# A change to a kernel

A Trainium2 kernel in raw Bass for eight cores. Each change is traced through the code before it is run; then its result is given, and at the end why.

## The inputs

From the reference program:

~~~python
D_MODEL = 1024
BATCH = 8
SEQ = 2048
DEPTH = 4
DEC_BATCH = 128
DEC_SEQ = 8
PAST_LEN = 16384
PAGE_SIZE = 128
E_MIX = 2 * D_MODEL
HEAD_DIM = 128
W_A = 6 * HEAD_DIM
W_B = 4 * HEAD_DIM
W_C = E_MIX - W_A - W_B
N_HEADS_A = W_A // HEAD_DIM
CHUNK = 128
POOL_WINDOWS = (2, 4, 8, 16)
N_POOL_GROUPS = len(POOL_WINDOWS)
POOL_GW = W_B // N_POOL_GROUPS
POOL_BUF = max(POOL_WINDOWS) - 1
CONV_W = 3
CONV_BUF = CONV_W - 1
EPS = 1e-6
IN_WIDTHS = (W_A, W_A, W_A, W_B, W_B, W_C, W_C, W_C, W_C)
IN_TOTAL = sum(IN_WIDTHS)
IN_SPLITS = tuple(int(s) for s in np.cumsum(IN_WIDTHS)[:-1])
kernel_name = "hymba_style_gmlp_pool_shortconv_decode_step"
def setup_inputs(seed: int = 0) -> dict:
    key = jax.random.key(seed)
    ks = jax.random.split(key, 16)
    f = jnp.float32
    nrm = lambda k, s: jax.random.normal(k, s, dtype=f)
    return {
        "x_prompt": nrm(ks[0], (BATCH, SEQ, D_MODEL)),
        "x_sample": nrm(ks[1], (DEC_BATCH, DEC_SEQ, D_MODEL)),
        "state_pool": nrm(ks[2], (DEPTH, DEC_BATCH, POOL_BUF, W_B)),
        "state_conv": nrm(ks[3], (DEPTH, DEC_BATCH, CONV_BUF, W_C)) * 0.5,
        "pre_norm_g": 1.0 + 0.05 * nrm(ks[4], (DEPTH, D_MODEL)),
        "w_in": nrm(ks[5], (DEPTH, D_MODEL, IN_TOTAL)) * D_MODEL ** -0.5,
        "v_norm_g": 1.0 + 0.05 * nrm(ks[6], (DEPTH, W_A)),
        "w_spatial": nrm(ks[7], (DEPTH, N_HEADS_A, CHUNK, CHUNK)) * CHUNK ** -0.5,
        "b_spatial": 1.0 + 0.1 * nrm(ks[8], (DEPTH, N_HEADS_A, CHUNK)),
        "w_pool_group": nrm(ks[9], (DEPTH, N_POOL_GROUPS, POOL_GW, POOL_GW)) * POOL_GW ** -0.5,
        "pool_scale": 1.0 + 0.1 * nrm(ks[10], (DEPTH, W_B)),
        "conv_w": nrm(ks[11], (DEPTH, CONV_W, W_C)) * CONV_W ** -0.5,
        "w_out": nrm(ks[12], (DEPTH, E_MIX, D_MODEL)) * E_MIX ** -0.5,
        "post_norm_g": 1.0 + 0.05 * nrm(ks[13], (DEPTH, D_MODEL)),
    }
~~~

## The kernel

This version passes the check below. Parts that the changes do not touch are left out, as marked.

~~~python
import numpy as np
from contextlib import ExitStack
import concourse.bass as bass
import concourse.mybir as mybir
from concourse.bass_utils import run_bass_kernel_spmd
F32 = mybir.dt.float32
BF16 = mybir.dt.bfloat16
AF = mybir.ActivationFunctionType
ALU = mybir.AluOpType
DEPTH = 4
D = 1024
SEQ = 2048
# ... lines 13 to 15 left out
WA, WB, WC = 768, 512, 768
# ... lines 17 to 21 left out
NT = 17
NTOK = NT * 128
CHUNKS = [(0, 512), (512, 512), (1024, 512), (1536, 512), (2048, 128)]
# ... lines 25 to 27 left out
NAR = 12
NHB = 3
NSTAT = 16
PW = 16 + 512
CW = 2 + 1024
def tile_columns():
    cols = []
    for h in range(6):
        cols += [("za", h, OFF_ZA + h * 128), ("u", h, OFF_U + h * 128)]
    for c in range(6):
        cols += [("cg", c, OFF_CG + c * 128), ("xc", c, OFF_XC + c * 128),
                 ("zc", c, OFF_ZC + c * 128), ("bg", c, OFF_BG + c * 128)]
    for gi in GI_ORDER:
        cols += [("p", gi, OFF_P + gi * 128), ("zb", gi, OFF_ZB + gi * 128)]
    return cols
# ... lines 43 to 57 left out
def plan_first():
# ... lines 59 to 67 left out
    for j in range(NT):
# ... lines 69 to 84 left out
        if j < KOUT:
# ... lines 86 to 88 left out
            last = ("mk", j, 7)
        else:
            pre = ("mk", KOUT - 1, 7) if j == KOUT else ("mm", j - 1)
            step(("mm", j), {"PE": 2.6}, [ready] + old + [(pre, 0.0)], j + 1.0, land_w[7])
            last = ("mm", j)
        step(("vs", j), {"ACT": 1.0}, [(last, 0.1)], j + 1.2)
        step(("vr", j), {"POOL": 1.1}, [(("vs", j), 0.0)], j + 1.2)
        step(("vn", j), {"DVE": 1.02}, [(("vr", j), 0.1)], j + 1.3)
    while steps:
        best = None
        for name, (engs, deps, lead, t0) in steps.items():
            if any(d in steps for d, _ in deps):
                continue
            if name[0] == "sq" and name[1] and ("sq", name[1] - 1) in steps:
                continue
# ... lines 104 to 139 left out
def emit(q, fn, reads=(), writes=(), dsem=None, extra=()):
    deps = {}
    def add(tok):
# ... lines 143 to 150 left out
    for r in reads:
        add(r.w)
    for w in writes:
        add(w.w)
        for tok in w.r.values():
            add(tok)
    for tok in extra:
        add(tok)
    for k, (s, v) in deps.items():
        if q.is_pe and s is q.sem:
            continue
        if q.waited.get(k, 0) >= v:
            continue
# ... lines 164 to 182 left out
def build_nc():
    nc = bass.Bass("TRN2", target_bir_lowering=False, dynamic_dma_scratch_size=8192)
    def din(name, shape):
        return nc.dram_tensor(name, list(shape), F32, kind="ExternalInput").ap()
    def dout(name, shape):
        return nc.dram_tensor(name, list(shape), F32, kind="ExternalOutput").ap()
    x_in = din("x_in", [NT, 128, D])
    sp_in = din("sp_in", [DEPTH, 128, 4 * SB * 23])
    sc_in = din("sc_in", [DEPTH, 128, 6 * SB * 10])
    rows0 = din("rows0", [1, D + WA])
    pre_g = din("pre_g", [DEPTH, 128, D])
    post_g = din("post_g", [DEPTH, 128, D])
# ... lines 195 to 203 left out
    w_out = din("w_out", [DEPTH, 2048, D])
    cstb_d = din("cstb", [128, 256])
    fac_d = din("fac", [128, 64])
    y_o = dout("y_o", [NT, 128, D])
# ... lines 208 to 212 left out
    x_mid = nc.dram_tensor("x_mid", [NT, 128, D], F32, kind="Internal").ap()
    with ExitStack() as es:
        E = es.enter_context
        def sb(name, shape, dt):
            return E(nc.sbuf_tensor("sb_" + name, list(shape), dt))
        PE = Q(nc.tensor, E(nc.semaphore("s_pe")), is_pe=True)
        ACT = Q(nc.scalar, E(nc.semaphore("s_act")))
        DVE = Q(nc.vector, E(nc.semaphore("s_dve")))
# ... lines 221 to 227 left out
        ps = E(nc.psum_tensor("ps", [128, 4096], F32))
        bank_res = [Res() for _ in range(8)]
# ... lines 230 to 234 left out
        stats = sb("stats", [128, NSTAT], F32)
# ... lines 236 to 240 left out
        pre_bc = sb("pre_bc", [128, D], F32)
        post_bc = sb("post_bc", [128, D], F32)
        vb_bc = sb("vb_bc", [128, WA], F32)
        samp_sb = sb("samp", [128, 1536], F32)
        samp = samp_sb[:, 0:4 * SB * 23]
        pcx = sb("pcx", [128, max(2 * PW, CW)], F32)
        hbuf = sb("hbuf", [128, NHB, D], BF16)
        hT = sb("hT", [128, 8, NTOK], BF16)
        mix = sb("mix", [128, 16, NTOK], BF16)
        wout = sb("wout", [128, 16, D], BF16)
        tex = sb("tex", [128, 8, 512], BF16)
        ring = sb("ring", [128, NSLOT * 1024], BF16)
        ar = sb("ar", [128, NAR, 512], F32)
# ... lines 254 to 258 left out
        R = {n: Res() for n in (
            "cstb", "fac", "neghalf", "pscale", "convw", "wmt", "bdt", "wpg", "pre", "post", "vb",
# ... lines 261 to 263 left out
        R_hT = [Res() for _ in range(NT)]
        R_mix = [[Res() for _ in range(NCH)] for _ in range(16)]
        R_vn = [Res() for _ in range(NT)]
        R_ar = [Res() for _ in range(NAR)]
        R_stat = [Res() for _ in range(NSTAT)]
        R_xd = [Res() for _ in range(NT)]
# ... lines 270 to 274 left out
        d_c = {n: mk_dsem("d_" + n) for n in (
            "cstb", "fac", "pscale", "convw", "wmt", "bdt", "wpg", "pre", "post", "vb", "samp")}
# ... lines 277 to 280 left out
        d_hT = [mk_dsem(f"d_hT{j}") for j in range(NT)]
        d_xst = [mk_dsem(f"d_x{j}") for j in range(NT)]
        d_out = mk_dsem("d_out", True)
        st = {"bank": 0, "ar": 0, "stat": 0, "lo": 0, "lay": 0}
        def alloc_banks(n=1):
            p = st["bank"]
# ... lines 287 to 290 left out
            st["bank"] = p + n
            return p
        def alloc_ar(n=1):
            p = st["ar"]
            if p + n > NAR or p < st["lo"]:
                p = st["lo"]
            st["ar"] = p + n
# ... lines 298 to 302 left out
        def bank(b, n=512):
            return ps[:, 512 * b:512 * b + n]
# ... lines 305 to 357 left out
        def act(out, in_, func, reads, writes, scale=1.0, accum=None, extra=()):
            kw = {}
            if accum is not None:
                kw["accum_out"] = accum
            return emit(ACT, lambda a: a.activation(out=out, in_=in_, func=func, scale=scale, **kw),
                        reads=reads, writes=writes, extra=extra)
        def tt(out, in0, in1, op, reads, writes):
            return emit(DVE, lambda v: v.tensor_tensor(out=out, in0=in0, in1=in1, op=op),
                        reads=reads, writes=writes)
        def stt(out, in0, scalar, in1, op0, op1, reads, writes):
            return emit(DVE, lambda v: v.scalar_tensor_tensor(out=out, in0=in0, scalar=scalar, in1=in1,
                                                              op0=op0, op1=op1),
                        reads=reads, writes=writes)
        def sp_dma(out, in_, reads, writes, dsem):
            return emit(SP, lambda s_: s_.dma_start(out=out, in_=in_), reads=reads, writes=writes, dsem=dsem)
        def pool_dma(out, in_, writes, dsem):
            return emit(POOL, lambda g: g.dma_start(out=out, in_=in_), writes=writes, dsem=dsem)
        def rstd(si):
            col = stats[:, si:si + 1]
            emit(POOL, lambda g: g.tensor_scalar(out=col, in0=col, scalar1=EPS, scalar2=None, op0=ALU.add),
                 reads=[R_stat[si]], writes=[R_stat[si]])
            emit(POOL, lambda g: g.tensor_tensor(out=col, in0=col, in1=neghalf[:], op=ALU.pow),
                 reads=[R_stat[si], R["neghalf"]], writes=[R_stat[si]])
            return col
        def mm8(b, wa, c0, n):
            def f(pe):
                for k in range(8):
                    ins = pe.matmul(bank(b, n), lhsT=wa.ap[:, k, :], rhs=hT[:, k, c0:c0 + n],
                                    start=(k == 0), stop=(k == 7))
                return ins
            emit(PE, f, reads=[R_hT[c0 // 128 + i] for i in range(n // 128)] + wa.res, writes=[bank_res[b]])
# ... lines 389 to 391 left out
        def seq(j):
            return (j + 1) % NT
        def load_x(l, j):
            p = (seq(j) % 4) * 2
            src = x_in[j] if l == 0 else x_mid[j]
            ap = ar[:, p:p + 2, :].rearrange("p a b -> p (a b)")
            xbufs[j] = (ap, [R_ar[p], R_ar[p + 1]])
            sp_dma(ap, src, [R_xd[j]], [R_ar[p], R_ar[p + 1]], d_ar[p])
        def load_x0(j, after=()):
            s = j % XSLOTS
            if s < 4:
                ap, rr, ds = ar[:, 2 * s:2 * s + 2, :].rearrange("p a b -> p (a b)"), [R_ar[2 * s], R_ar[2 * s + 1]], d_ar[2 * s]
            else:
                k = s - 4
                ap, rr, ds = wout_f[:, k * D:(k + 1) * D], [R_wout[2 * k], R_wout[2 * k + 1]], d_x0[k]
# ... lines 407 to 410 left out
        def norm_sq(j, junk, rj):
            x, rx = xap(j)
            si = alloc_stat()
            act(junk, x, AF.Square, reads=rx, writes=[rj, R_stat[si]],
                scale=float(D) ** -0.5, accum=stats[:, si:si + 1])
            return si
        def norm_h(j, si, hb):
            x, rx = xap(j)
            stt(hbuf[:, hb, :], x, stats[:, si:si + 1], pre_bc[:], ALU.mult, ALU.mult,
                reads=rx + [R_stat[si], R["pre"]], writes=[R_hb[hb]])
        def pe_transpose(j, b):
            hb = j % NHB
            pt = ps[:, 512 * b:512 * b + 512].bitcast(BF16)
# ... lines 424 to 428 left out
        def evac_transpose(j, b, q):
            src = ps[:, 512 * b:512 * b + 512].bitcast(BF16).rearrange("p (k t) -> p k t", k=8)
            dst = hT[:, :, j * 128:(j + 1) * 128]
            if q is ACT:
                act(dst, src, AF.Copy, reads=[bank_res[b]], writes=[R_hT[j]])
# ... lines 434 to 438 left out
        def v_mm(l, j, b, ks=None):
            wv = W[l]["v"]
            br = [bank_res[b], bank_res[b + 1]]
            def vmm(pe, ks=range(8)):
                for k in ks:
                    for (c0, n, bo) in ((0, 512, 0), (512, 256, 1)):
                        ins = pe.matmul(ps[:, 512 * (b + bo):512 * (b + bo) + n],
                                        lhsT=hT[:, k, j * 128:(j + 1) * 128], rhs=wv.ap[:, k, c0:c0 + n],
                                        start=(k == 0), stop=(k == 7))
                return ins
            if j == 0 or ks:
                for k in ks or range(8):
                    emit(PE, lambda pe: vmm(pe, (k,)), reads=[R_hT[j], wv.kres[k]], writes=br)
            else:
                emit(PE, lambda pe: vmm(pe, range(8)), reads=[R_hT[j]] + wv.kres, writes=br)
        def v_sq(j, b, junk=None):
            si = alloc_stat()
            ju = 8 + j % 2
            ja, rj = junk or (ar[:, ju, :].bitcast(BF16)[:, 0:WA], R_ar[ju])
            act(ja, ps[:, 512 * b:512 * b + WA], AF.Square,
                reads=[bank_res[b], bank_res[b + 1]], writes=[rj, R_stat[si]],
                scale=float(WA) ** -0.5, accum=stats[:, si:si + 1])
            return si
        def v_ev(l, j, b, si):
            br = [bank_res[b], bank_res[b + 1]]
            vps = ps[:, 512 * b:512 * b + WA]
            rs = stats[:, si:si + 1]
            ex = toks_of(mixc_res) if j == 0 else []
            if j == NT - 1:
                sv = 10
                sap = ar[:, sv:sv + 2, :].rearrange("p a b -> p (a b)")[:, 0:WA]
                stt(sap, vps, rs, vb_bc[:], ALU.mult, ALU.mult,
                    reads=br + [R_stat[si], R["vb"]], writes=[R_ar[sv], R_ar[sv + 1]])
                sp_dma(vs_o[l], sap, [R_ar[sv], R_ar[sv + 1]], [], d_out)
                emit(DVE, lambda v: v.tensor_copy(vn[:, j, :], sap), reads=[R_ar[sv], R_ar[sv + 1]],
                     writes=[R_vn[j]])
            else:
                emit(DVE, lambda v: v.scalar_tensor_tensor(out=vn[:, j, :], in0=vps, scalar=rs, in1=vb_bc[:],
                                                           op0=ALU.mult, op1=ALU.mult),
                     reads=br + [R_stat[si], R["vb"]], writes=[R_vn[j]], extra=ex)
        def v_job(l, j):
            b = alloc_banks(2)
            v_mm(l, j, b)
            si = v_sq(j, b)
            rstd(si)
            v_ev(l, j, b, si)
# ... lines 485 to 489 left out
        def load_vb(src):
            sp_dma(vb_bc[:], src, [], [R["vb"]], d_c["vb"])
# ... lines 492 to 496 left out
        def mask_small():
            m = cstb[:, 1, :].unsqueeze(1).to_broadcast([128, 6, 128])
            tt(wmt[:], wmt[:], m, ALU.mult, [R["wmt"], R["cstb"]], [R["wmt"]])
            tt(bdt[:], bdt[:], m, ALU.mult, [R["bdt"], R["cstb"]], [R["bdt"]])
# ... lines 501 to 506 left out
        SETS = ((0, 1, 2), (5, 3, 4))
# ... lines 508 to 511 left out
        def t_in(q, i):
            (B11, r11), (B12, r12) = hblk(0, 2 * q), hblk(0, 2 * q + 1)
            (B21, r21), (B22, r22) = hblk(1, 2 * q), hblk(1, 2 * q + 1)
            T3, T2, T1, T4 = Tin[4 - 4 * q:8 - 4 * q]
            out, a, b_, op = ((T3, (B22, r22), (B12, r12), ALU.subtract), (T2, T3, (B11, r11), ALU.add),
                              (T1, (B22, r22), T2, ALU.subtract), (T4, (B21, r21), T2, ALU.subtract))[i]
            tt(out[0], a[0], b_[0], op, a[1] + b_[1], out[1])
        class Pair:
            def __init__(self, w1, w2):
# ... lines 521 to 525 left out
                self.S = []
                for _ in range(3):
# ... lines 528 to 535 left out
                    self.S.append((ap, [R_S[k]], ex))
                (s1, r1, e1), (s2, r2, e2), (s4, r4, e4) = self.S
# ... lines 538 to 540 left out
                t(s1, A21[0], A22[0], ALU.add, w2.res, r1, e1)
                t(s2, s1, A11[0], ALU.subtract, r1 + w1.res, r2, e2)
                t(s4, A12[0], s2, ALU.subtract, r2 + w1.res, r4, e4)
# ... lines 544 to 547 left out
        def prod4(lhs, lres, rhs, b, first):
            def f(pe):
                for k in range(4):
                    ins = pe.matmul(bank(b), lhsT=lhs[:, k, :], rhs=rhs[0][:, k, :], start=(first and k == 0),
# ... lines 552 to 558 left out
        def wino_flush():
            for name in ("a", "p4", "b", "u", "m", "c", "z"):
# ... lines 561 to 565 left out
        def unit(p, q, c11, c12, nxt, ex):
            X, Z, Y = SETS[un["set"]]
            un["set"] ^= 1
            T3, T2, T1, T4 = Tin[4 - 4 * q:8 - 4 * q]
            B11, B21, B22 = hblk(0, 2 * q), hblk(1, 2 * q), hblk(1, 2 * q + 1)
            (s1, r1, _), (s2, r2, _), (s4, r4, _) = p.S
            at = lambda name: [g() for g in ex.get(name, [])]
            at("0")
            p5, u1, v = alloc_ar(), alloc_ar(), alloc_ar()
            prod4(p.A11[0], p.A11[1], B11, X, True)
            act(bank(Y), bank(X), AF.Copy, reads=[bank_res[X]], writes=[bank_res[Y]])
            prod4(s1, r1, T1, Z, True)
            act(ar[:, p5, :], bank(Z), AF.Copy, reads=[bank_res[Z]], writes=[R_ar[p5]])
            at("1")
            hook("a")
            hook("p4")
            at("2")
            hook("b")
            prod4(s2, r2, T2, Y, False)
            act(ar[:, u1, :], bank(Y), AF.Copy, reads=[bank_res[Y]], writes=[R_ar[u1]])
            hook("u")
            at("3")
            prod4(s4, r4, B22, Z, False)
            tt(ar[:, u1, :], bank(Z), ar[:, u1, :], ALU.add, [bank_res[Z], R_ar[u1]], [R_ar[u1]])
            hook("m")
            at("4")
            prod4(p.A12[0], p.A12[1], B21, X, False)
            c11(bank(X), bank_res[X])
            hook("c")
            at("5")
            prod4(p.A21[0], [p.r3] + p.w2.res, T3, Y, False)
            act(ar[:, v, :], bank(Y), AF.Copy, reads=[bank_res[Y]], writes=[R_ar[v]])
            c12(ar[:, u1, :], R_ar[u1])
# ... lines 599 to 601 left out
            def m22():
                tt(ar[:, v, :], ar[:, v, :], ar[:, p5, :], ALU.add, [R_ar[v], R_ar[p5]], [R_ar[v]])
                return ar[:, v, :], R_ar[v]
            d = nxt(m22, (bank(Y), bank_res[Y]))
            d["p4"] = [lambda: prod4(p.A22[0], p.A22[1], T4, Y, False)]
            pend.append(d)
        def sx(i):
            return samp_sb[:, 960 + 128 * i:1088 + 128 * i]
        def copy_to_ar(ap, r, func):
            k = alloc_ar()
            act(ar[:, k, :], ap, func, reads=[r], writes=[R_ar[k]])
            return ar[:, k, :], R_ar[k]
# ... lines 614 to 616 left out
        def a_unit(l, h, q, p, prep, work=()):
            bb = post_bc[:, h * 128:(h + 1) * 128]
            so, ga = {}, {}
            def spatial(ci):
                c0, n = CHUNKS[ci]
                nj, j0 = n // 128, c0 // 128
                wsrc = wmt if ci < 4 else bdt
                b = spare()
                def f(pe):
                    for jj in range(nj):
                        ins = pe.matmul(ps[:, 512 * b + jj * 128:512 * b + (jj + 1) * 128],
# ... lines 628 to 632 left out
            def bias(ci, b):
                c0, n = CHUNKS[ci]
                nj = n // 128
                if ci < 4:
                    k = alloc_ar()
                    o, ro = ar[:, k, 0:n], R_ar[k]
                    bia = bb.unsqueeze(1).to_broadcast([128, nj, 128])
                    tt(o.rearrange("p (n t) -> p n t", t=128), bank(b, n).rearrange("p (n t) -> p n t", t=128),
                       bia, ALU.add, [bank_res[b], R["post"]], [ro])
                else:
                    o, ro = sx(2), R_sx[2]
                    bia = bb[:, 0:ST].unsqueeze(1).to_broadcast([128, SB, ST])
                    tt(s16(o), s16(bank(b, n)), bia, ALU.add, [bank_res[b], R["post"]], [ro])
                so[ci] = (o, ro)
            def s_za():
                b = spare()
                mm8(b, p.w1, *n4)
                act(sx(0), bank(b, 128), AF.Silu, reads=[bank_res[b]], writes=[R_sx[0]])
            def s_u():
# ... lines 652 to 654 left out
                tt(sx(1), bank(b, 128), sx(0), ALU.mult, [bank_res[b], R_sx[0]], [R_sx[1]])
            def s_fin():
                bias(4, spatial(4))
                tt(mix[:, h, 2048:2176], so[4][0], sx(1), ALU.mult, [so[4][1], R_sx[1]], [R_mix[h][4]])
# ... lines 659 to 663 left out
            def gate(i, ap, r):
                g, rg = ga[i]
                tt(g, ap, g, ALU.mult, [r, rg], [rg])
            def final(i):
                ci = 2 * q + i
                c0, n = CHUNKS[ci]
                tt(mix[:, h, c0:c0 + n], so[ci][0], ga[i][0], ALU.mult, [so[ci][1], ga[i][1]], [R_mix[h][ci]])
# ... lines 671 to 689 left out
        def a_stage(l, p, work=()):
            got = {0: p}
            st["ar"] = 0
# ... lines 693 to 706 left out
        def c_pairs(l, c, q, pa, pb, prep_a, prep_b, vn_t):
            lc = l * 6 + c
            cw = convw[:, lc * 3:lc * 3 + 3]
            X = csmp[:, c]
            rs = [R["samp"]]
            cg, xs, ys, gs = {}, {}, {}, {}
            def tap0(taps, yv, rd, ry):
                emit(ACT, lambda a_: a_.activation(out=yv, in_=taps[0], func=AF.Copy, scale=cw[:, 0:1]),
                     reads=list(rd) + [R["convw"]], writes=[ry])
            def tap(t_, taps, yv, rd, ry):
                stt(yv, taps[t_], cw[:, t_:t_ + 1], yv, ALU.mult, ALU.add, list(rd) + [R["convw"], ry], [ry])
            def staps():
                return [X[:, :, i:i + 8] for i in range(3)], s16(sx(1)), rs, R_sx[1]
            def s_cg():
                b = spare()
                mm8(b, pa.w1, *n4)
                act(sx(0), bank(b, 128), AF.Copy, reads=[bank_res[b]], writes=[R_sx[0]])
            def s_xc():
# ... lines 725 to 727 left out
                tt(X[:, :, 2:10], s16(bank(b, 128)), s16(sx(0)), ALU.mult, [bank_res[b], R_sx[0]], rs)
            def s_zc():
                b = spare()
                mm8(b, pb.w1, *n4)
                act(sx(2), bank(b, 128), AF.Silu, reads=[bank_res[b]], writes=[R_sx[2]])
            def s_bg():
# ... lines 734 to 736 left out
                tt(sx(2), bank(b, 128), sx(2), ALU.mult, [bank_res[b], R_sx[2]], [R_sx[2]])
                emit(DVE, lambda v: v.tensor_tensor(out=mix[:, 10 + c, 2048:2176], in0=sx(1), in1=sx(2), op=ALU.mult),
                     reads=[R_sx[1], R_sx[2]], writes=[R_mix[10 + c][4]], extra=vn_t)
            def cg1(ap, r):
                cg[0] = copy_to_ar(ap, r, AF.Copy)
            def cg2(ap, r):
                cg[1] = (ap, r)
            def cx1(m22):
# ... lines 745 to 750 left out
                tt(cxb[:, 514:1026], ap, cg[1][0], ALU.mult, [r, cg[1][1]], [R_pc[1]])
            def cx0(ap, r):
                tt(cxb[:, 2:514], ap, cg[0][0], ALU.mult, [r, cg[0][1]], [R_pc[0]])
            def ptaps(i):
                if i not in ys:
                    ys[i] = alloc_ar()
                return [cxb[:, i * 512 + t_:i * 512 + t_ + 512] for t_ in range(3)], ar[:, ys[i], :], \
                    (R_pc if i else R_pc[0:1]), R_ar[ys[i]]
# ... lines 759 to 765 left out
            def gate(i, ap, r):
                g, rg = gs[i]
                tt(g, ap, g, ALU.mult, [r, rg], [rg])
            def final(i):
                ci = 2 * q + i
                c0, n = CHUNKS[ci]
                g, rg = gs[i]
                y, ry = ar[:, ys[i], :], R_ar[ys[i]]
                emit(DVE, lambda v: v.tensor_tensor(out=mix[:, 10 + c, c0:c0 + n], in0=y, in1=g, op=ALU.mult),
# ... lines 775 to 795 left out
        def c_stage(l, pr):
            vn_t = toks_of(R_vn)
            for c in range(6):
# ... lines 799 to 806 left out
                if c == 5:
                    sp_dma(nsc_s[l], samp[:, 0:6 * SB * 10], [R["samp"]], [], d_out)
                    sp_dma(samp, sp_in[l], [], [R["samp"]] + R_sx, d_c["samp"])
                c_pairs(l, c, 1, pa, pb, [lambda: prep(1)], [], vn_t)
                pr = got
        def b_stage(l):
# ... lines 813 to 818 left out
            st["ar"] = 0
            st["bank"] = 7
            job = None
            for gi in GI_ORDER:
                order = (0, 1, 2, 3, 4) if gi else (4, 0, 1, 2, 3)
                if gi == 0:
                    st["lo"] = 4
                    load_x(l, NT - 1)
# ... lines 827 to 829 left out
                for ci in order:
                    c0, n = CHUNKS[ci]
                    b = alloc_banks()
                    mm8(b, wp, c0, n)
# ... lines 834 to 837 left out
                    dd = mix[:, 6 + gi, c0:c0 + n]
                    if ci < 4:
                        cur = pbuf[ci % 2]
                        rc = [R_pc[ci % 2]]
                        if ci == 0:
                            emit(DVE, lambda v: v.memset(cur[:, 0:16], 0.0), writes=rc)
                        else:
                            prv = pbuf[(ci - 1) % 2]
                            act(cur[:, 0:16], prv[:, 512:528], AF.Copy, reads=[R_pc[(ci - 1) % 2]], writes=rc)
                        act(cur[:, 16:528], bank(b), AF.Copy, reads=[bank_res[b]], writes=rc)
                        if gi == 0:
                            if ci == 0:
                                act(cur[:, 15:16], cur[:, 16:17], AF.Copy, reads=rc, writes=rc)
                            tt(dd, cur[:, 15:527], cur[:, 16:528], ALU.subtract, rc, [R_mix[6 + gi][ci]])
                        else:
                            s = alloc_ar()
                            S = ar[:, s, :]
                            ini = 0.0 if ci == 0 else ar[:, prevS[0], 511:512]
                            rds = rc + ([] if ci == 0 else [R_ar[prevS[0]]])
                            emit(DVE, lambda v: v.tensor_tensor_scan(
                                out=S, data0=cur[:, 16:528], data1=cur[:, 16 - w:528 - w], initial=ini,
                                op0=ALU.add, op1=ALU.subtract), reads=rds, writes=[R_ar[s]])
                            if ci == 0:
                                tt(S[:, 0:16], S[:, 0:16], fac[:, gi, :], ALU.mult, [R_ar[s], R["fac"]], [R_ar[s]])
                            stt(dd, cur[:, 16:528], float(-w), S, ALU.mult, ALU.add, rc + [R_ar[s]],
                                [R_mix[6 + gi][ci]])
                            prevS[0] = s
                        if ci == 3:
                            act(stp[:, gi, :], cur[:, 528 - HB:528], AF.Copy, reads=rc, writes=[R["stp"]])
                    else:
                        P = psmp[:, gi]
                        rs = [R["samp"]]
                        act(P[:, :, HB:23], s16(bank(b, n)), AF.Copy, reads=[bank_res[b]], writes=rs)
                        d3 = s16(dd)
                        if gi == 0:
                            tt(d3, P[:, :, HB - 1:22], P[:, :, HB:23], ALU.subtract, rs, [R_mix[6 + gi][ci]])
                        else:
                            src, rsrc, lead, step = P, rs, HB, 1
                            while step < w:
# ... lines 877 to 879 left out
                                o = ar[:, q, 0:SB * ln].rearrange("p (s k) -> p s k", k=ln)
                                tot = ln + step
                                base = src.shape[2] - tot
                                tt(o, src[:, :, base + step:base + tot], src[:, :, base:base + ln], ALU.add,
                                   rsrc, [R_ar[q]])
                                src, rsrc, step = o, [R_ar[q]], step * 2
                            stt(d3, P[:, :, HB:23], float(-w), src, ALU.mult, ALU.add, rs + rsrc,
# ... lines 887 to 889 left out
                for ci in order:
                    c0, n = CHUNKS[ci]
                    b = alloc_banks()
                    mm8(b, wz, c0, n)
                    gz = alloc_ar()
                    act(ar[:, gz, 0:n], bank(b, n), AF.Silu, reads=[bank_res[b]], writes=[R_ar[gz]])
                    flush()
                    def group(gi=gi, ci=ci, c0=c0, n=n, gz=gz):
                        b = alloc_banks()
                        dd = mix[:, 6 + gi, c0:c0 + n]
                        rm = R_mix[6 + gi][ci]
                        emit(PE, lambda pe: pe.matmul(bank(b, n), lhsT=wpg[:, gi, :], rhs=dd, start=True, stop=True),
                             reads=[rm, R["wpg"]], writes=[bank_res[b]])
                        stt(dd, bank(b, n), pscale[:, l * 4 + gi:l * 4 + gi + 1], ar[:, gz, 0:n], ALU.mult, ALU.mult,
                            reads=[bank_res[b], R_ar[gz], R["pscale"]], writes=[rm])
                    late[0] = group
                    if gi == 0 and ci == 1:
                        job.s_job(0)
                if gi == 3:
                    slots_a = wp.slots + wz.slots
                    for k in range(8):
                        wout_piece(l, k)
                elif gi == 2:
                    slots_a += wp.slots + wz.slots
                    for k in range(8, 16):
                        wout_piece(l, k)
                elif gi == 1:
                    slots_b = wp.slots + wz.slots
                    slots_b += need(W[l][("p", 0)]).slots + need(W[l][("zb", 0)]).slots
                    job = Out(l, slots_a, slots_b)
                    job.t3()
                release(wp)
                release(wz)
            flush()
            st["lo"] = 0
            job.t1()
            sp_dma(nsp_p[l], stp[:].rearrange("p a b -> p (a b)"), [R["stp"]], [], d_out)
            sp_dma(nsp_s[l], samp, [R["samp"]], [], d_out)
            return job
        class Out:
            def __init__(self, l, slots_a, slots_b):
                self.l = l
                self.last = l == DEPTH - 1
                four = lambda sl: ring[:, sl[0] * 1024:(sl[0] + 4) * 1024].rearrange("p (k e) -> p k e", k=8)
                assert slots_a == list(range(slots_a[0], slots_a[0] + 4))
                assert slots_b == list(range(slots_b[0], slots_b[0] + 4))
                self.B11, self.B12 = wout[:, 0:8, 0:512], wout[:, 0:8, 512:1024]
                self.B21, self.B22 = wout[:, 8:16, 0:512], wout[:, 8:16, 512:1024]
                self.T3, self.T1, self.T2 = four(slots_a), four(slots_b), tex[:]
                self.rT3 = [slot_res[i] for i in slots_a]
                self.rT1 = [slot_res[i] for i in slots_b]
                self.rT2, self.rT4 = [R_tex], [Res()]
                self.rlo, self.rhi = R_wout[0:8], R_wout[8:16]
                self.Rt = [[Res() for _ in range(NT)] for _ in range(2)]
                self.rp5, self.ru1, self.rjunk = Res(), Res(), Res()
                self.p5, self.u1 = samp_sb[:, 0:512], samp_sb[:, 512:1024]
# ... lines 946 to 951 stand in the diff
            def t3(self):
                self.dve(self.T3, self.B22, self.B12, ALU.subtract, self.rlo + self.rhi, self.rT3)
            def t2(self):
                self.dve(self.T2, self.T3, self.B11, ALU.add, self.rT3 + self.rlo, self.rT2, toks_of(R_S[0:8]))
            def t1(self):
                self.dve(self.T1, self.B22, self.T2, ALU.subtract, self.rT2 + self.rhi, self.rT1)
            def t4(self):
                self.dve(self.B12, self.B21, self.T2, ALU.subtract, self.rT2 + self.rlo + self.rhi, self.rT4,
                         extra=[self.plain_tok])
            def blk(self, h, t):
                return mix[:, 8 * h:8 * h + 8, t * 128:(t + 1) * 128]
            def mixw(self, h, t):
                ci = min(t // 4, 4)
                return [R_mix[k][ci].w for k in range(8 * h, 8 * h + 8)]
            def s_job(self, p):
                t1, t2 = 2 * p, 2 * p + 1
                Rt = self.Rt
                flat = lambda ap: ap.rearrange("p (k t) -> p k t", k=8)
                if p == 0:
                    s1, s2, s4 = ((flat(hbuf[:, i, :]), R_hb[i]) for i in range(3))
                else:
                    i = p % 2
                    if p <= 2:
                        t = NT - 1 if p == 1 else 0
                        s1, s2 = (self.blk(1, t), Rt[1][t]), (self.blk(0, t), Rt[0][t])
                    else:
                        t = 2 * (p - 3)
                        s1, s2 = (self.blk(1, t), Rt[1][t]), (self.blk(1, t + 1), Rt[1][t + 1])
                    s4 = (flat(pcx[:, i * PW:i * PW + 512].bitcast(BF16)), R_pc[i])
                s3 = (self.blk(0, t2), Rt[0][t2])
                self.S[p] = (s1, s2, s3, s4)
                ex = self.mixw(0, t1) + self.mixw(1, t1) + (toks_of(R_S[8:14]) if p == 0 else [])
                A11, A12, A21, A22 = self.blk(0, t1), self.blk(1, t1), self.blk(0, t2), self.blk(1, t2)
                self.dve(s1[0], A21, A22, ALU.add, [Rt[0][t2], Rt[1][t2]], [s1[1]], ex)
                self.dve(s2[0], s1[0], A11, ALU.subtract, [s1[1], Rt[0][t1]], [s2[1]], ex)
                self.dve(s4[0], A12, s2[0], ALU.subtract, [Rt[1][t1], s2[1]], [s4[1]], ex)
                self.dve(s3[0], A11, A21, ALU.subtract, [Rt[0][t1]], [s3[1]], ex)
            def prod(self, lhs, rhs, rhs_res, b, first, ex=()):
                def f(pe):
                    for k in range(8):
                        ins = pe.matmul(bank(b), lhsT=lhs[0][:, k, :], rhs=rhs[:, k, :], start=(first and k == 0),
                                        stop=(k == 7), skip_group_check=not first)
                    return ins
                emit(PE, f, reads=[lhs[1]] + rhs_res, writes=[bank_res[b]], extra=ex)
            def plain(self):
                t = NT - 1
                b = self.bs = 4
                def f(pe):
                    for k in range(16):
                        for half in range(2):
                            ins = pe.matmul(bank(b + half), lhsT=mix[:, k, t * 128:(t + 1) * 128],
                                            rhs=wout[:, k, half * 512:(half + 1) * 512],
                                            start=(k == 0), stop=(k == 15))
                    return ins
                self.plain_tok = emit(PE, f, reads=[R_mix[k][4] for k in range(16)] + R_wout +
                                      [self.Rt[0][t], self.Rt[1][t]], writes=[bank_res[b], bank_res[b + 1]])
            def banks(self, p):
                b = 4 * (p % 2)
                return b, b + 1, b + 2, b + 3
            def row(self, j):
                if j == NT - 1:
                    return self.bs
                return 4 * ((j // 2) % 2) + 2 * (j % 2)
# ... lines 1015 to 1037 stand in the diff
                if not self.last:
                    si = self.nsi[j] = norm_sq(j, samp_sb[:, 1024:1536].bitcast(BF16), self.rjunk)
                    rstd(si)
            def nh(self, j):
                if self.last:
                    return
                hb = seq(j) % NHB
                norm_h(j, self.nsi[j], hb)
                t_job(j, hb)
                if seq(j) + 4 < NT:
                    load_x(self.l, seq(j) + 3)
            def c22(self, n):
                X, Z, Y, Wb = self.banks(n)
                self.dve(bank(Wb), bank(Y), self.p5, ALU.add, [bank_res[Y], self.rp5], [bank_res[Wb]])
            def p4(self, n):
                t2 = 2 * n + 1
                X, Z, Y, Wb = self.banks(n)
                self.prod((self.blk(1, t2), self.Rt[1][t2]), self.B12, self.rlo + self.rT4, Y, False)
            def run(self):
                l, last = self.l, self.last
                prev2 = lambda n: NT - 1 if n == 0 else 2 * n - 1
                self.plain()
                load_x(l, 1)
# ... lines 1061 to 1070 stand in the diff
                        self.prod(s1, self.T1, self.rT1, Z, True)
                    if n >= 1:
                        self.nsq(prev2(n - 1))
                        self.c22(n - 1)
                    if cur:
                        act(self.p5, bank(Z), AF.Copy, reads=[bank_res[Z]], writes=[self.rp5],
                            extra=toks_of([R["samp"]]))
                    if n >= 1:
                        self.post_g(2 * n - 2)
                        self.post_add(2 * n - 2)
                    if cur:
                        self.prod(A11, self.B11, self.rlo, X, True, self.mixw(0, t1))
                        act(bank(Y), bank(X), AF.Copy, reads=[bank_res[X]], writes=[bank_res[Y]])
                    if n >= 1:
                        self.nsq(2 * n - 2)
                    if n == 0:
                        self.t4()
                    if n + 1 < NP:
                        self.s_job(n + 1)
                    if n >= 1:
                        self.p4(n - 1)
                    self.post_sq(prev2(n))
                    if cur:
                        self.prod(s4, self.B22, self.rhi, Z, False)
                    if n >= 1:
                        self.nh(2 * n - 2)
                        self.nh(prev2(n - 1))
                    if cur:
                        self.prod(s2, self.T2, self.rT2, Y, False)
                    self.post_g(prev2(n))
                    if cur:
                        act(self.u1, bank(Y), AF.Copy, reads=[bank_res[Y]], writes=[self.ru1],
                            extra=toks_of([R["samp"]]))
                        self.dve(bank(Z), bank(Z), self.u1, ALU.add, [bank_res[Z], self.ru1], [bank_res[Z]])
                    self.post_add(prev2(n))
                    if cur:
                        self.prod(A12, self.B21, self.rhi, X, False, self.mixw(1, t1))
                        self.post_sq(t1)
                        self.prod(s3, self.T3, self.rT3, Y, False)
                        if not last and 3 <= n <= 6:
                            ex = toks_of([R_mix[k][ci] for k in range(8) for ci in range(2)] + self.Rt[0][0:6])
# ... lines 1112 to 1117 stand in the diff
                vs = {}
                def vsq(j, b):
                    vs[j] = v_sq(j, b, (tex[:, 0:2, 0:384], R_tex))
                    rstd(vs[j])
                v_mm(l, 0, 0)
                self.nsq(t1 - 1)
                self.c22((NT - 3) // 2)
                self.post_g(t1)
                vsq(0, 0)
                v_mm(l, 1, 2)
                self.p4((NT - 3) // 2)
                self.post_add(t1)
                v_ev(l, 0, 0, vs[0])
                vsq(1, 2)
                v_mm(l, 2, 0)
                self.nh(t1 - 1)
                self.post_sq(t2)
                v_ev(l, 1, 2, vs[1])
                self.nsq(t1)
                v_mm(l, 3, 2)
                self.post_g(t2)
                vsq(2, 0)
                self.nh(t1)
                v_ev(l, 2, 0, vs[2])
                self.post_add(t2)
                v_mm(l, 4, 4)
                vsq(3, 2)
                v_ev(l, 3, 2, vs[3])
                self.nsq(t2)
                v_mm(l, 5, 6)
                vsq(4, 4)
                v_ev(l, 4, 4, vs[4])
                self.nh(t2)
                vsq(5, 6)
                v_ev(l, 5, 6, vs[5])
                st["bank"] = 0
                sp_dma(samp[:, 0:960], sc_in[l], [], [R["samp"], self.rp5, self.ru1, self.rjunk] + R_sx, d_c["samp"])
                sp_dma(post_bc[:, 0:768], b_sp[l], [], [R["post"]], d_c["post"])
                st["lay"] = l
        emit(POOL, lambda g: g.memset(neghalf[:], -0.5), writes=[R["neghalf"]])
        emit(ACT, lambda a_: a_.activation(out=stats[:, 0:1], in_=neghalf[:], func=AF.Square),
             reads=[R["neghalf"]], writes=[R_stat[0]])
        rows = mix[0:1, 8:10, :].rearrange("p k t -> p (k t)").bitcast(F32)
        v_row = rows[:, D:D + WA]
        g_row = rows[:, 0:D]
        one = rows[:, D + WA:D + WA + 128]
# ... lines 1164 to 1166 left out
        emit(SP, lambda s_: s_.dma_start(out=rows[:, 0:D + WA], in_=rows0), writes=[r_row], dsem=d_row)
# ... lines 1168 to 1175 left out
        def spread(row, rr, n, b):
            for h in range(0, n, 512):
                m = min(512, n - h)
                emit(PE, lambda pe: pe.matmul(bank(b + h // 512, m), lhsT=one, rhs=row[:, h:h + m], start=True,
                                              stop=True), reads=[rr, r_one], writes=[bank_res[b + h // 512]])
        def spread_copy(n, dst, rd, b):
            emit(DVE, lambda v: v.tensor_copy(dst, ps[:, 512 * b:512 * b + n]),
                 reads=[bank_res[b], bank_res[b + 1]], writes=[rd])
        spread(g_row, r_row, D, 0)
        spread_copy(D, pre_bc[:], R["pre"], 0)
# ... lines 1186 to 1188 left out
        for (kind, j, *k), eng in plan_first():
            if kind == "sq":
                stat_of[j] = norm_sq(j, samp_sb[:, 1024:1536].bitcast(BF16), r_junk)
            elif kind == "rs":
                rstd(stat_of[j])
            elif kind == "nm":
# ... lines 1195 to 1197 left out
                if j + XSLOTS < NT:
                    load_x0(j + XSLOTS)
                if j == 6:
                    sp_dma(pscale[:], pscale_d, [], [R["pscale"]], d_c["pscale"])
                    sp_dma(fac[:], fac_d.rearrange("p (a b) -> p a b", a=4), [], [R["fac"]], d_c["fac"])
                    sp_dma(convw[:], convw_d, [], [R["convw"]], d_c["convw"])
                    sp_dma(samp[:, 0:960], sc_in[0], [], [R["samp"]], d_c["samp"])
                    sp_dma(post_bc[:, 0:768], b_sp[0], [], [R["post"]], d_c["post"])
# ... lines 1206 to 1231 left out
        for l in range(DEPTH):
            last = l == DEPTH - 1
            if l > 0:
                for j in range(6, NT):
# ... lines 1236 to 1239 left out
                    if j == NT - 2:
# ... lines 1241 to 1243 left out
            if l == 0:
                load_wpg(0)
                psv = pscale[:].rearrange("p (l g) -> p l g", g=4)
                for gi, w in enumerate(POOL_W):
                    emit(DVE, lambda v: v.tensor_scalar(out=psv[:, :, gi], in0=psv[:, :, gi], scalar1=1.0 / w,
                                                        scalar2=None, op0=ALU.mult),
                         reads=[R["pscale"]], writes=[R["pscale"]])
            if not last:
                load_spatial(l + 1)
                load_vb(v_g[l + 1])
                sp_dma(pre_bc[:], pre_g[l + 1], [], [R["pre"]], d_c["pre"])
            sp_dma(post_bc[:], post_g[l], [], [R["post"]], d_c["post"])
            c_stage(l, pr)
            sp_dma(nsc_p[l], stc[:].rearrange("p a b -> p (a b)"), [R["stc"]], [], d_out)
            job = b_stage(l)
            if not last:
                load_wpg(l + 1)
            job.run()
        for dsm in d_xst + [d_out]:
# ... lines 1263 to 1266 left out
def kernel(x_prompt, x_sample, state_pool, state_conv, pre_norm_g, w_in, v_norm_g,
# ... lines 1268 to 1281 left out
    for i, (_, _, c0) in enumerate(TILE_COLS):
        w_t[:, i] = wk[:, :, :, c0:c0 + 128].transpose(0, 2, 1, 3)
# ... lines 1284 to 1289 left out
    shared = {
        "rows0": f(np.concatenate([pre_norm_g[0], v_norm_g[0]])[None, :]), "pre_g": bc(pre_norm_g), "post_g": bc(post_norm_g), "v_g": bc(v_norm_g),
# ... lines 1292 to 1298 left out
    for b in range(NCORE):
# ... lines 1300 to 1304 left out
        in_maps.append({
            "x_in": np.concatenate([x_prompt[b].reshape(16, 128, D), x_sample[ss].reshape(1, 128, D)], axis=0),
# ... lines 1307 to 1310 left out
    y = np.stack([rs[b]["y_o"] for b in range(NCORE)], axis=0)
    y_p = y[:, :16].reshape(NCORE, SEQ, D)
    y_s = y[:, 16].reshape(NCORE * SB, ST, D)
# ... lines 1314 to 1321 left out
    return tuple(np.ascontiguousarray(a.astype(np.float32)) for a in (y_p, y_s, nsp_p, nsc_p, nsp_s, nsc_s, vs))
~~~

## The check

Each version is built for the chip and then run in the instruction-level simulator with its race detector on. The run must end, and the outputs must be finite and agree with the reference within bounds. A version can fail by a data race, a semaphore race, a deadlock, NaN or inf, wrong values, a read of memory that it has not written, or a refusal by the build. The simulator fills memory that was never written with NaN and refuses most reads of bytes that still belong to an earlier tile. The race detector takes semaphore waits and drains, with what follows from them, as order. Queue order serves between TensorE's matmuls and transposes, except in the row-tile case below; on another engine it does not order a compute instruction's write after an earlier compute instruction's read, whatever the distance. It also counts as data races, when nothing orders them, two engines on one PSUM bank and 32-partition quadrant, reads included; two matmuls from different row tiles of one tiling mode into one bank and quadrant; and two Pool instructions in which different Q7 cores both read or both write the same 16 partitions, the cores being counted from each operand's start partition. A wait on an engine's compute instruction covers its earlier compute instructions. Most reads of SBUF or PSUM bytes last written under another tensor's name are refused, padding included.

## Change 1, to the kernel above

~~~diff
--- before.py
+++ after.py
@@ -946,6 +946,7 @@
                 self.S = {}
                 self.si = {}
                 self.nsi = {}
+                self.sqt = {}
             def dve(self, out, a, b, op, reads, writes, extra=()):
                 emit(DVE, lambda v: v.tensor_tensor(out=out, in0=a, in1=b, op=op), reads=reads, writes=writes,
                      extra=extra)
@@ -1015,23 +1016,25 @@
             def post_sq(self, j):
                 b = self.row(j)
                 br = [bank_res[b], bank_res[b + 1]]
-                tm = 8 + (seq(j) % 2) * 2
                 si = self.si[j] = alloc_stat()
-                act(ar[:, tm, :].bitcast(BF16), ps[:, 512 * b:512 * b + D], AF.Square, reads=br,
-                    writes=[R_ar[tm], R_ar[tm + 1], R_stat[si]], scale=float(D) ** -0.5, accum=stats[:, si:si + 1])
+                self.sqt[j] = act(samp_sb[:, 1024:1536].bitcast(BF16), ps[:, 512 * b:512 * b + D], AF.Square, reads=br,
+                                  writes=[self.rjunk, R_stat[si]], scale=float(D) ** -0.5, accum=stats[:, si:si + 1])
                 rstd(si)
             def post_g(self, j):
                 b = self.row(j)
-                si = self.si[j]
                 tm = 8 + (seq(j) % 2) * 2
-                stt(ar[:, tm:tm + 2, :].rearrange("p a b -> p (a b)"), ps[:, 512 * b:512 * b + D],
-                    stats[:, si:si + 1], post_bc[:], ALU.mult, ALU.mult,
-                    reads=[bank_res[b], bank_res[b + 1], R_stat[si], R["post"]], writes=[R_ar[tm], R_ar[tm + 1]])
+                self.dve(ar[:, tm:tm + 2, :].rearrange("p a b -> p (a b)"), ps[:, 512 * b:512 * b + D], post_bc[:],
+                         ALU.mult, [bank_res[b], bank_res[b + 1], R["post"]], [R_ar[tm], R_ar[tm + 1]], [self.sqt[j]])
             def post_add(self, j):
                 tm = 8 + (seq(j) % 2) * 2
                 x, rx = xap(j)
-                tt(x, x, ar[:, tm:tm + 2, :].rearrange("p a b -> p (a b)"), ALU.add, rx + [R_ar[tm], R_ar[tm + 1]], rx)
-                sp_dma((y_o if self.last else x_mid)[j], x, rx, [R_xd[j]], d_xst[j])
+                si = self.si[j]
+                cols = ((0, D),) if not self.last or j < NT - 2 else ((0, 512), (512, D))
+                t = ar[:, tm:tm + 2, :].rearrange("p a b -> p (a b)")
+                for c0, c1 in cols:
+                    stt(x[:, c0:c1], t[:, c0:c1], stats[:, si:si + 1], x[:, c0:c1], ALU.mult, ALU.add,
+                        rx + [R_ar[tm], R_ar[tm + 1], R_stat[si]], rx)
+                    sp_dma((y_o if self.last else x_mid)[j][:, c0:c1], x[:, c0:c1], rx, [R_xd[j]], d_xst[j])
                 if self.last and 4 <= seq(j) + 3 < NT:
                     load_x(self.l, seq(j) + 2)
             def nsq(self, j):
@@ -1061,10 +1064,13 @@
                 load_x(l, 2)
                 NP = (NT - 1) // 2
                 vstat = {}
-                for n in range(NP + (1 if last else 0)):
+                for n in range(NP):
                     cur = n < NP
                     t1 = 2 * n
                     X, Z, Y, Wb = self.banks(n)
+                    if cur and last and n == NP - 1:
+                        self.last_pair(n)
+                        continue
                     if cur:
                         s1, s2, s3, s4 = self.S[n]
                         A11, A12 = (self.blk(0, t1), self.Rt[0][t1]), (self.blk(1, t1), self.Rt[1][t1])
@@ -1112,6 +1118,35 @@
                             load_wv(l + 1, range(2 * n - 6, 2 * n - 4), ex)
                 if not last:
                     self.border()
+            def last_pair(self, n):
+                t1 = 2 * n
+                X, Z, Y, Wb = self.banks(n)
+                s1, s2, s3, s4 = self.S[n]
+                self.c22(n - 1)
+                self.prod((self.blk(0, t1), self.Rt[0][t1]), self.B11, self.rlo, X, True, self.mixw(0, t1))
+                act(bank(Y), bank(X), AF.Copy, reads=[bank_res[X]], writes=[bank_res[Y]])
+                self.prod(s1, self.T1, self.rT1, Z, True)
+                act(self.p5, bank(Z), AF.Copy, reads=[bank_res[Z]], writes=[self.rp5])
+                self.post_g(t1 - 2)
+                self.post_add(t1 - 2)
+                self.p4(n - 1)
+                self.post_sq(t1 - 1)
+                self.prod(s2, self.T2, self.rT2, Y, False)
+                act(self.u1, bank(Y), AF.Copy, reads=[bank_res[Y]], writes=[self.ru1])
+                self.post_g(t1 - 1)
+                self.prod(s4, self.B22, self.rhi, Z, False)
+                self.dve(bank(Z), bank(Z), self.u1, ALU.add, [bank_res[Z], self.ru1], [bank_res[Z]])
+                self.post_add(t1 - 1)
+                self.prod(s3, self.T3, self.rT3, Y, False)
+                self.c22(n)
+                self.prod((self.blk(1, t1), self.Rt[1][t1]), self.B21, self.rhi, X, False, self.mixw(1, t1))
+                self.post_sq(t1)
+                self.p4(n)
+                self.post_g(t1)
+                self.post_sq(t1 + 1)
+                self.post_add(t1)
+                self.post_g(t1 + 1)
+                self.post_add(t1 + 1)
             def border(self):
                 l = self.l + 1
                 t1, t2 = NT - 3, NT - 2
~~~

### Trace

1. The hunks, in order.
- `self.sqt = {}`: a new dict of ScalarE tokens.
- `post_sq`: the Square's junk output moves from `ar[:, tm, :]` to `samp_sb[:, 1024:1536]` as bf16, under `self.rjunk`. The token is kept.
- `post_g`: becomes a `tensor_tensor` of two PSUM banks with `post_bc` into `ar[tm:tm+2]`. The read of `R_stat[si]` goes, `extra=[self.sqt[j]]` comes.
- `post_add`: becomes an `stt` computing `t * rstd + x`. For the last layer and j >= 15 it is split into columns 0:512 and 512:1024, each with a DMA on `d_xst[j]`.
- `run`: the loop is `range(NP)`, and n = 7 of the last layer calls `last_pair`.
- `last_pair`: reorders trip 7 and the former trip 8. It touches banks 0 to 7, `p5`, `u1`, `ar` 0 to 11.

2. Operands. `samp_sb[:, 1024:1536]` is 512 fp32 = 1024 bf16, equal to D. The new `tensor_tensor` has one PSUM input and one SBUF input. The `stt` has two SBUF tensors and an SBUF pointer scalar, all from partition 0. The result is x + (psum * g) * rstd, the old value with the multiplications reassociated. No allocation grows.

3. Bank conflict in `post_g`. Can VectorE read the row banks while the ScalarE Square still reads them? The old order came through `R_stat[si]`. `emit` orders a read only after the writer, `add(r.w)`, so two readers are unordered by `bank_res`. The line `[self.sqt[j]]` supplies the wait. Every `post_g(j)` follows its `post_sq(j)`: `prev2(n)` in the same trip, `2n-2` from the previous trip's `post_sq(t1)`, 12, 13, 14, 15 in `last_pair`, and 14, 15 in `border`. Closed by that token.

4. The statistic. `post_add` now reads `R_stat[si]`, whose last writer is the Pool `pow` of `rstd`. Can the column be reallocated before the later read? With NSTAT = 16, `post_sq(t1)` in trip n is followed by one `nsq` before `post_add(2n-2)` in trip n+1. In `border`, `post_sq(t2)` is followed by `nsq(t1)` and `vsq(2, 0)`, then `post_add(t2)`. For t1 = 14: `nsq(13)` and `vsq(0, 0)`. The column survives. A later reallocation writes `R_stat[si]` and so waits on `w.r`.

5. The `tm` buffers. `post_sq` no longer writes `R_ar[tm]`, so `post_g` is the sole writer and `post_add` the reader. seq(14) = 15 gives tm = 10, seq(15) = 16 gives tm = 8. The order `post_g(14)`, `post_sq(15)`, `post_add(14)`, `post_g(15)`, `post_add(15)` never overwrites an unread buffer. The write after the earlier `post_add` read is tracked through `R_ar[tm].r`.

6. The junk bytes. `samp` covers 4 * SB * 23 columns. SB = 128 / 8 = 16 gives 1472, so the junk region 1024:1536 overlaps `samp` in columns 1024 to 1471. It also overlaps `sx(0)` to `sx(2)`, columns 960 to 1343. `b_stage` ends with `sp_dma(nsp_s[l], samp, [R["samp"]], [], d_out)`, a DMA that reads all 1472 columns. It is recorded on `R["samp"]`, while `self.rjunk` is a fresh `Res()` with no history.

7. Who waits for that DMA? In trip 0 the first ScalarE instruction is `act(self.p5, bank(Z), ..., extra=toks_of([R["samp"]]))`. It comes before `self.post_sq(prev2(n))` = `post_sq(16)`, the first junk write. ScalarE has therefore already waited for the `samp` tokens, the DMA's `d_out` value among them, before the Square. The earlier `sx` readers precede `sp_dma(samp, sp_in[l], [], [R["samp"]] + R_sx, ...)`, whose completion the same engine observed in `b_stage`. Lines 1061 to 1070 show only `load_x` between `plain` and the loop. `toks_of` is left out; its use with `writes` semantics in `extra` is all that is visible. The suspicion closes on the `extra` of the `p5` copy.

8. Junk against junk. `post_sq` and `nsq` both list `self.rjunk` in `writes`, so each waits on `w.w`; only TensorE skips its own semaphore. The reload `sp_dma(samp[:, 0:960], sc_in[l], ...)` lists `self.rjunk` as well. In the last layer `last_pair` drops the `samp` extra on `p5` and `u1`, but trip 0 of that layer already carried it.

9. Banks in `last_pair`, n = 7: X, Z, Y, Wb = 4, 5, 6, 7; pair 6 uses 0 to 3. `row(12)` = 0, `row(13)` = 2, `row(14)` = 4, `row(15)` = 6. `c22(6)` reads `p5` before `act(self.p5, ...)` overwrites it; `rp5` readers order that. Bank 4 was read by `post_g(10)` in trip 6 and bank 6 by `post_g(11)`, and the new writes list `bank_res`, so they wait on those readers.

10. Values and written-bits. The Trainium skill, "PSUM — Partial Sum Buffer", states that ScalarE writes leave the bits alone and a matmul without `first_mm` adds only where the bit is set. Bank 6 is seeded by the ScalarE copy of P1, then `prod(s2, T2, Y, False)` adds. Its bits were set by `p4(5)` in trip 6, and no `first=True` touches bank 6 in between: the two `True` products hit banks 4 and 5 only. Z = P5, copied to `p5`, then + s4·B22, then + `u1` (P1 + s2·T2). Y gains s3·T3, `c22(7)` writes Wb = Y + `p5`, then `p4(7)` adds to Y after waiting for that read. X = P1 + A12·B21. All four quadrants equal those of the old order.

11. Two engines on one bank in `last_pair`. The copy X to Y reads bank 4; the next bank 4 access is the PE write, ordered by `w.r`. `act(self.u1, bank(Y))` reads bank 6, and `c22(7)` reads it only after `prod(s3, ...)`, which waited for that copy. `post_sq(14)` waits on the VectorE write of bank 5 and the PE write of bank 4. `post_sq(15)` waits on `p4(7)` and `c22(7)`. `post_g(14)` on banks 4 and 5 can overlap `p4(7)` on bank 6, a different bank.

12. The x buffers. Loads in the last layer: `post_add(j)` for seq 1 to 13 loads j + 3. `post_add(11)`, `(12)` load 14 and 15, both issued before use. seq 14 and above load nothing. The removed trip 8 held `nh`, which returns when `self.last`; the visible part of `nsq` is guarded by `if not self.last`.

13. The split store, j = 15 and 16. First `stt` on 0:512, DMA one. The second `stt` writes `rx`, so it waits for DMA one's read token. DMA two writes `R_xd[j]` and waits on DMA one too. Can a wait on `d_xst[j]` be met by mixed increments? DMA two is issued only after the value v + 16 is reached, so v + 16 comes from DMA one alone and v + 32 needs both. For j = 16 no load follows, since seq(16) + 3 = 3. The counting in `emit` and the final waits are left out; the same semaphore already accumulates once per layer. Columns 0:1024 are all stored.

14. Weighing. No wait cycle arises, since every dependency points to an earlier emitted instruction. No fault was found. The riskiest new access is the Square writing `samp_sb[:, 1024:1536]` while the `nsp_s` DMA reads `samp`, closed by `extra=toks_of([R["samp"]])` on the `p5` copy in trip 0. Second is the bank read in `post_g`, closed by `self.sqt[j]`. The version is expected to pass.

Verdict before the run: it passes the check (chance of passing: 85 in 100).

### Result

The version passed the check. It also gave the right result on a Trainium2 chip.

## Why change 1 passed

A near version failed with a data race:

~~~text
PsumBankConflict: PSUM bank conflict (core 0): DVE READ(ps) and the earlier Activation READ(ps) both use PSUM bank 4, partitions 0-31, and nothing orders them: the earlier instruction is Activation instruction #348 and engine DVE is only synchronized with Activation instructions through #345.
Prior Instruction I-5032 : ACT Activation out=[dt.bfloat16@sb_samp_set+2048:[[3072, 128], [1, 1024]], dt.float32@sb_stats_set+2:[[16, 128], [1, 1]]] in=[dt.float32@ps_set+2048:[[4096, 128], [1, 1024]], 0, 0.03125, 0] func=ActivationFunctionType.Square  update:S[s_act]++1
[cut]
~~~

From that version to this one:

~~~diff
--- before.py
+++ after.py
@@ -947,4 +947,5 @@
                 self.si = {}
                 self.nsi = {}
+                self.sqt = {}
             def dve(self, out, a, b, op, reads, writes, extra=()):
                 emit(DVE, lambda v: v.tensor_tensor(out=out, in0=a, in1=b, op=op), reads=reads, writes=writes,
@@ -1017,12 +1018,12 @@
                 br = [bank_res[b], bank_res[b + 1]]
                 si = self.si[j] = alloc_stat()
-                act(samp_sb[:, 1024:1536].bitcast(BF16), ps[:, 512 * b:512 * b + D], AF.Square, reads=br,
-                    writes=[self.rjunk, R_stat[si]], scale=float(D) ** -0.5, accum=stats[:, si:si + 1])
+                self.sqt[j] = act(samp_sb[:, 1024:1536].bitcast(BF16), ps[:, 512 * b:512 * b + D], AF.Square, reads=br,
+                                  writes=[self.rjunk, R_stat[si]], scale=float(D) ** -0.5, accum=stats[:, si:si + 1])
                 rstd(si)
             def post_g(self, j):
                 b = self.row(j)
                 tm = 8 + (seq(j) % 2) * 2
-                tt(ar[:, tm:tm + 2, :].rearrange("p a b -> p (a b)"), ps[:, 512 * b:512 * b + D], post_bc[:], ALU.mult,
-                   [bank_res[b], bank_res[b + 1], R["post"]], [R_ar[tm], R_ar[tm + 1]])
+                self.dve(ar[:, tm:tm + 2, :].rearrange("p a b -> p (a b)"), ps[:, 512 * b:512 * b + D], post_bc[:],
+                         ALU.mult, [bank_res[b], bank_res[b + 1], R["post"]], [R_ar[tm], R_ar[tm + 1]], [self.sqt[j]])
             def post_add(self, j):
                 tm = 8 + (seq(j) % 2) * 2
~~~

The weakest place was `post_g`. In the kernel before the change it read `R_stat[si]`, whose last writer is the Pool `pow` in `rstd`, and that chain made VectorE wait for the ScalarE Square. A second order came from `R_ar[tm]`: the old Square listed it in `writes` and so did `post_g`, which therefore waited on `w.w`. The change moves the statistic to `post_add` and the Square's junk output to `self.rjunk`, so both orders go and `post_sq` and `post_g` become two plain readers of the same banks. The code decides what follows: `emit` gives a read only `add(r.w)`, so readers are not ordered against each other. The Trainium skill, "PSUM — Partial Sum Buffer", states that two engines on one bank and quadrant collide even when both only read, with status 1004 and mostly wrong data for the readers. The message agrees.

The line that keeps it right is `self.sqt[j] = act(...)` together with `[self.sqt[j]]` as the `extra` of the `post_g` multiply. The near version lacks both. Its message names a VectorE read of bank 4, partitions 0-31, against Square I-5032. That Square reads `ps_set+2048`, 1024 columns, which is banks 4 and 5, with scale 0.03125 = 1024 ** -0.5, and writes `sb_samp_set+2048`. This is `post_sq`, likely `post_sq(16)` with `self.bs = 4`. The VectorE side is cut, but is likely the `tt` of `post_g`. VectorE had waited only through #345, the Square is #348.

The trace in hindsight. Step 3 decided it: it saw that the order through `R_stat[si]` was gone and that `[self.sqt[j]]` replaces it, the exact pair of the near version's message. It named only one of the two lost orders: the old Square also wrote `R_ar[tm]`, which `post_g` writes, and step 5 noted that this write was gone without drawing that consequence. The token covers both, so the conclusion stands. Step 6 rested on SB = 16, derived from the reference shapes, and step 7 on `toks_of`, which is left out. Step 12 spoke of the visible part of `nsq`, but all of it is printed: its `def` line ends a hunk of the diff and the kernel text goes on with `if not self.last:`. Step 13 rested on the unprinted counting in `emit` and the final waits. The pass settles the doubts of steps 6, 7 and 13, and the chip run supports the written-bit reasoning of step 10.

To carry over. When a change removes an operand from an instruction that reads PSUM, or moves an output that it shared with another reader, check whether those dependencies were all that ordered it after another engine's read of the same bank. A tracker that orders reads only after writers needs an explicit token or another such dependency there.
